# A change to a kernel

A Trainium2 kernel in raw Bass. Each change is traced through the code before it is run; then its result is given, and at the end why.

## The inputs

From the reference program:

~~~python
D_MODEL = 2048
BATCH = 1
SEQ = 256
DEPTH = 1
ATTN_WIDTH = D_MODEL // 2
SSM_WIDTH = D_MODEL - ATTN_WIDTH
HEAD_DIM = 128
N_HEADS = ATTN_WIDTH // HEAD_DIM
ROT_DIM = HEAD_DIM // 4
ROPE_THETA = 500000.0
DILATED_PATTERNS = ((128, 1), (512, 4), (2048, 16))
ATT_BLOCK = 128
SSM_GROUP = 16
N_SSM_GROUPS = SSM_WIDTH // SSM_GROUP
SSM_STATE = 64
DT_MIN = 1e-3
DT_MAX = 1e-1
D_FF = -(-8 * D_MODEL // (3 * 256)) * 256
IN_WIDTH = 3 * ATTN_WIDTH + SSM_WIDTH
RMS_EPS = 1e-6
N_MEM = 256
LRU_WIDTH = D_MODEL
LRU_BLOCKS = 16
LRU_BLOCK_DIM = LRU_WIDTH // LRU_BLOCKS
CONV_WIDTH = 4
LRU_C = 8.0
N_Q_HEADS = 16
N_KV_HEADS = 4
Q_GROUP = N_Q_HEADS // N_KV_HEADS
WINDOW = 128
BLOCK = 128
N_X_HEADS = 4
X_HEAD_DIM = D_MODEL // N_X_HEADS
D_FF_2 = 4 * D_MODEL
N_BRANCH = 3
ROPE_THETA_2 = 10000.0
EPS = 1e-6
SPLITS = (LRU_WIDTH, LRU_WIDTH, N_Q_HEADS * HEAD_DIM, N_KV_HEADS * HEAD_DIM,
          N_KV_HEADS * HEAD_DIM, N_X_HEADS * X_HEAD_DIM, N_BRANCH * D_MODEL)
def setup_inputs(seed=0):
    out = dict(first_inputs(seed))
    for name, value in second_inputs(seed + 1).items():
        if name != "x":
            out[name + "_2"] = value
    return out
def setup_inputs(seed=0):
    import zlib
    import numpy as np
    out = dict(_drawn_inputs(seed))
    spreads = {}
    factors = {'norm1_g': 5.095,
     'a_re': 200.0,
     'log_dt': 2.679,
     'b_re': 12.067,
     'b_im': 12.04,
     'c_re': 11.556,
     'c_im': 12.088,
     'b_glu': 8.0,
     'norm2_g': 2.972,
     'norm_mem_2': 6.925,
     'br_f_2': 200.0,
     'bi_f_2': 190.862,
     'br_b_2': 200.0,
     'bi_b_2': 193.295,
     'attn_sink_2': 176.576,
     'conv_b_2': 8.0,
     'wr_f_2': 4.773,
     'wi_f_2': 2.736,
     'wr_b_2': 4.746,
     'wi_b_2': 2.699,
     'a_im': 3.06,
     'w_br_attn_2': 3.225}
    for name, (base, spread) in spreads.items():
        noise = np.random.default_rng([zlib.crc32(name.encode()), seed]).standard_normal(out[name].shape)
        drawn = base * np.exp(spread * noise) if base else spread * noise
        out[name] = __import__('jax').numpy.asarray(drawn.astype(out[name].dtype))
    for name, factor in factors.items():
        out[name] = (out[name] * factor).astype(out[name].dtype)
    return out
~~~

## The kernel

This version passes the check below. Parts that the changes do not touch are left out, as marked.

~~~python
import math
from contextlib import ExitStack
import numpy as np
import concourse.bass as bass
from concourse import mybir
D = 2048
T = 256
P = 128
KT = D // P
AW = 1024
HD = 128
H1 = AW // HD
# ... lines 13 to 15 left out
UT = AW // P
# ... lines 17 to 35 left out
class At:
    def __init__(self, reg, k, c):
        self.reg, self.k, self.c = reg, k, c
    def __call__(self, mul=1, add=0):
        c = mul * self.c + add
        if self.reg is None:
            return c
        e = self.reg if mul * self.k == 1 else self.reg * (mul * self.k)
        return e + c if c > 0 else e - (-c) if c < 0 else e
    def plus(self, n):
        return At(self.reg, self.k, self.c + n)
    def before(self):
        return self.plus(-1)
    def times(self, n):
        return At(self.reg, self.k * n, self.c * n)
    def halved(self):
        return At(self.reg, self.k // 2, self.c // 2)
def wait(eng, sem, value):
    if not isinstance(value, int) or value > 0:
        eng.wait_ge(sem, value)
# ... lines 56 to 62 left out
        self.first, self.evacs = Gemm.bodies_before, Gemm.evacs_before
# ... lines 64 to 78 left out
def program(nc, A, out):
# ... lines 80 to 82 left out
    in_u = Gemm(A["w_in_u"], 2, unroll=2)
    in_qk = Gemm(A["w_in_qk"], 4, unroll=2)
    in_v = Gemm(A["w_in_v"], 2, unroll=2)
    mem_k = Gemm(A["w_mem_k"], 4, unroll=2)
# ... lines 87 to 104 left out
    with ctx:
        def sb(name, shape, dt=f32):
            return ctx.enter_context(nc.sbuf_tensor(name, shape, dt))
        def sem(name):
            return ctx.enter_context(nc.semaphore(name))
# ... lines 110 to 114 left out
        UH = sb("u_hi", [P, KT, T], f32r)
        UL = sb("u_lo", [P, KT, T], f32r)
        H = sb("residual", [P, KT, T])
        ZP = sb("projections", [P, 2 * KT, T])
        Q2 = sb("late", [P, 4096])
# ... lines 120 to 122 left out
        ones = sb("ones", [P, P])
# ... lines 124 to 126 left out
        rms = sb("rms", [P, 2, T])
# ... lines 128 to 130 left out
        consts = sb("consts", [P, 4])
# ... lines 132 to 134 left out
        row_cols = sb("row_cols", [P, 8])
# ... lines 136 to 157 left out
        mem_raw = [view(wk, 0, [4, T]), view(wk, 1024, [4, T]), ZP[:, 24:28, :], ZP[:, 28:32, :]]
        b_raw = [view(q2, 0, [PAIRS, 32]), view(q2, 1024, [PAIRS, 32])]
        b_bar = [view(q2, 2048, [PAIRS, 32]), view(q2, 3072, [PAIRS, 32])]
        h_rows = H[:, :, :].rearrange("p a t -> p (a t)").rearrange("p (n d) -> p n d", n=2)
# ... lines 162 to 166 left out
        stage_rows = ZP[:, 8:24, :].rearrange("p a t -> p (a t)").rearrange("p (n d) -> p n d", n=2)
# ... lines 168 to 194 left out
        in_scratch = nc.dram_tensor("in_scratch", [UT, P, 4, T], f32).ap()
# ... lines 196 to 198 left out
        bank_a = ctx.enter_context(nc.psum_tensor("bank_a", [P, 2, T], f32))
# ... lines 200 to 205 left out
        evac = [sem(f"evac{n}") for n in range(2)]
        x_in = [sem(f"x_in{n}") for n in range(4)]
        mem_in = [sem(f"mem_in{n}") for n in range(4)]
# ... lines 209 to 212 left out
        xl_done, mh_done, ml_done = sem("xl_done"), sem("mh_done"), sem("ml_done")
        stage_in, row_sq, in_root, ident_in = sem("stage_in"), sem("row_sq"), sem("in_root"), sem("ident_in")
        pool_link, dve_link, act_link = sem("pool_link"), sem("dve_link"), sem("act_link")
        hi_done, lo_done, mm_done = sem("hi_done"), sem("lo_done"), sem("mm_done")
        angle_in, theta_done, angle_done, bbar_done = sem("angle_in"), sem("theta_done"), sem("angle_done"), sem("bbar_done")
# ... lines 218 to 223 stand in the diff
        cs_in = sem("cs_in")
        qk_sin, rope_done, scores_done = sem("qk_sin"), sem("rope_done"), sem("scores_done")
# ... lines 226 to 244 left out
        ones_set = sem("ones_set")
# ... lines 246 to 261 stand in the diff
            sp.dma_start(vecs[:, :], A["vecs"]).then_inc(vecs_in, 16)
# ... lines 263 to 279 stand in the diff
                            sp.dma_start(H[:, 4 * j:4 * j + 4, :], A["x"][:, 4 * j:4 * j + 4, :]).then_inc(x_in[j], 16)
                        wait(sp, lo_done, b(SLOTS, SLOTS * g.first + j - RING + 1))
                        sp.dma_start(RAW[:, j % RING:j % RING + 1, 0:g.kt * GC],
                                     g.w[ix(b(2, j // UNITS)), j % UNITS].rearrange("a p n -> p a n"))\
                          .then_inc(raw_in[j % RING], 16)
# ... lines 285 to 291 stand in the diff
                                         .rearrange("a p n -> p (a n)")).then_inc(bias_in, 16)
            for n in range(8):
                sp.wait_ge(x_final, n + 1)
                cols = slice(512 * (n % 4), 512 * (n % 4) + 512)
                sp.dma_start(out[:, n // 4, cols], h_rows[:, n // 4, cols]).then_inc(stored, 16)
            sp.wait_ge(stored, 16 * 8)
        @block.tensor
        def _(pe):
# ... lines 300 to 362 left out
            def unit_pairs(g, b, j, rows_before, late=None):
# ... lines 364 to 389 left out
                weights_hi()
# ... lines 391 to 397 stand in the diff
                mm.then_inc(bu_done, 1)
            def ssm_out(q):
                wait(pe, h_done, q(4, 4))
                wait(pe, cs_in, q(16, 16))
                wait(pe, yt_done, q())
                for part in range(2):
                    for i in range(4):
                        mm = pe.matmul(bank_y[32 * i:32 * i + 32, 0, :], c_stage[:, part, 32 * i:32 * i + 32],
                                       state_h[i][:, part, :], start=part == 0, stop=part == 1)
# ... lines 407 to 413 stand in the diff
                if slot == 4:
                    ssm_in(q, 2 * half + 1)
# ... lines 416 to 441 left out
            def rows_spread(n):
                pe.wait_ge(row_diag, n + 1)
                pe.matmul(bank_a[:, 0, :], ones[:, :], rms[:, 1, :], start=True, stop=True).then_inc(row_spread, 1)
# ... lines 445 to 450 stand in the diff
                        mm = pe.transpose(bank[:, q % 2, n * P:(n + 1) * P], b_bar[n][:, 4 * q:4 * q + 4, :], ident[:, :])
                mm.then_inc(bt_done, 1)
            def residual_turned(c, before, source):
                if before:
                    pe.wait_ge(hg_done, c + 1)
                else:
                    pe.wait_ge(evac[0], out_ssm.evacs + c + 1)
                    pe.wait_ge(evac[1], out_ssm.evacs + c + 1)
                if c >= 2:
                    pe.wait_ge(res_lo, before + c - 1)
# ... lines 461 to 469 left out
            x, u = (XH, XL, 0), (UH, UL, 0)
            for b, _ in in_u.stretches(pe, peel=True):
                for j in range(SLOTS):
# ... lines 473 to 482 stand in the diff
                for j in range(SLOTS):
                    ssm(j, b, 0)
                    units(in_qk, b, j, x)
# ... lines 486 to 502 left out
            q7 = At(None, 0, 7)
            for b, _ in out_attn.stretches(pe, peel=True):
                for j in range(SLOTS):
# ... lines 506 to 514 stand in the diff
                        pe.wait_ge(oh_done, 2 * j + 2)
                    rows(out_attn, b, j, x, rows_before=True, late=late)
            ssm_out(q7)
# ... lines 518 to 621 left out
            def memory(slot, b):
                h, half = b.halved(), b.c % 2
# ... lines 624 to 692 left out
            for n, (up, down) in enumerate(ffn2):
                for b, _ in up.stretches(pe, peel=True):
                    for j in range(SLOTS):
                        if n == 0 and first_of(b):
                            if j == 0:
                                pe.wait_ge(y_sq, 8)
                                pe.wait_ge(evac[1], up.evacs)
# ... lines 700 to 702 left out
                                sum_turned(3)
# ... lines 704 to 712 stand in the diff
                        late = (up_lo, 8 * n + j + 1) if b() == 0 else None
# ... lines 714 to 725 left out
        def stream(eng, g, split, late, events, tail=None):
            for b, _ in g.stretches(eng, peel=True):
                for j in range(SLOTS):
                    split(g, b, j)
                    if j >= LAG:
                        events(j - LAG, b)
                    elif isinstance(b(), int) and b() == 0:
                        if late:
                            late[0](SLOTS - LAG + j, late[1])
                        if j == LAG - 1 and tail:
                            tail()
                    else:
                        events(SLOTS - LAG + j, b.before())
            return events, At(None, 0, g.bodies - 1)
        @block.scalar
        def _(act):
# ... lines 742 to 746 left out
            def upper(g, b, j):
                wait(act, raw_in[j % RING], b(32, 32 * g.first + 16 * (j // RING) + 16))
# ... lines 749 to 760 stand in the diff
                pass
            act.wait_ge(vecs_in, 16)
            act.activation(small[:, 0, :], vec("log_dt"), ACT.Exp).then_inc(angle_in, 1)
            def upper_and_x(g, b, j):
                if b() == 0 and j < 4:
                    act.wait_ge(x_in[j], 16)
                    for k in range(4 * j, 4 * j + 4):
                        ins = act.activation(XH[:, k, :], H[:, k, :], ACT.Copy, scale=vec("norm1", k, 1))
                    ins.then_inc(xh_done, 1)
# ... lines 770 to 785 stand in the diff
                link(act.activation(small[:, 7, :], small[:, 6, :], ACT.Abs))
                act.activation(small[:, 8, :], small[:, 6, :], ACT.Sin, scale=TWO_PI)
                act.activation(small[:, 9, :], small[:, 7, :], ACT.Sin, scale=-TWO_PI, bias=consts[:, 1:2])\
                   .then_inc(angle_done, 1)
            def tables_started():
# ... lines 791 to 820 stand in the diff
                act.wait_ge(made, first // 4 + 1)
                act.dma_start(in_scratch[first:first + 4, :, segment, :].rearrange("q p t -> p q t"),
                              parts[:, at + first:at + first + 4, :].bitcast(f32)).then_inc(out_done, 16)
            def tables(s, par):
                wait(act, frac_done, s(1, 1))
                act.activation(acyc, kcyc, ACT.Abs).then_inc(abs_done, 1)
                act.activation(sin_t[par], kcyc, ACT.Sin, scale=-TWO_PI)
                wait(act, abs_done, s(1, 1))
                act.activation(cos_t[par], acyc, ACT.Sin, scale=-TWO_PI, bias=consts[:, 1:2]).then_inc(trig_done, 1)
# ... lines 830 to 832 left out
            def attention(slot, h):
# ... lines 834 to 838 left out
                if slot == 6:
                    wait(act, nmax_done, h(1, 1))
                    for n in range(2):
                        ins = act.activation(probs[:, n, :], rot_tmp[:, n, :], ACT.Exp, scale=SCALE, bias=small[:, 20, n:n + 1],
                                             accum_out=small[:, 19, n:n + 1])
# ... lines 844 to 853 left out
            def upper_out(h):
                wait(act, pv_done, h(1, 1))
                act.activation(XH[:, ix(h()), :], bank_a[:, 0:1, :], ACT.Copy).then_inc(oh_done, 1)
            def qk_events(slot, b):
                ssm(slot, b, 0)
                if b() == 0 and slot == 0:
                    act.wait_ge(evac[1], in_u.evacs + 2)
                    input_upper(4)
                if b() == 0 and slot == 1:
# ... lines 863 to 878 stand in the diff
            def mem_k_events(slot, b):
# ... lines 880 to 888 left out
            def gelu_part(start, stop):
                act.wait_ge(yt_done, stop)
                link(act.activation(ZP[:, start:stop, :], ZP[:, start:stop, :], ACT.Gelu_apprx_tanh))
                act.activation(XH[:, UT + start:UT + stop, :], ZP[:, start:stop, :], ACT.Copy).then_inc(yh_done, 1)
            def out_attn_events(slot, b):
                if slot == 5 and b() in (1, 2):
# ... lines 895 to 913 stand in the diff
            late = stream(act, out_attn, upper, late, blocks(out_attn_events))
            def gelu_y():
                gelu_part(7, 8)
            def glu_events(slot, b):
                gidx, half = slot // 2, slot // 4
                if slot % 2 == 1:
                    act.wait_ge(mm_done, SLOTS * glu.first + slot + 1)
                    for n in range(2):
                        ins = act.activation(ZP[:, UT + 2 * gidx + n, :], GP[:, 2 * (gidx % 2) + n, 0:T], ACT.Sigmoid,
                                             bias=vec("b_glu", 2 * gidx + n, 1))
                    ins.then_inc(evac[gidx % 2], 1)
                if slot in (3, 7):
                    act.wait_ge(gated, half + 1)
# ... lines 927 to 929 left out
            def residual_hi(c, before, gain):
                act.wait_ge(res_turned, before + c + 1)
# ... lines 932 to 935 left out
            def row_square(source, sums, n, b, count):
                act.wait_ge(h_sq, count)
                act.activation(acc[:, :, :].rearrange("p a t -> p (a t)"), source[:, n, 512 * b:512 * b + 512], ACT.Square,
                               accum_out=sums[:, n, b:b + 1]).then_inc(h_sq, 1)
# ... lines 940 to 993 left out
            def lru_constants():
                link(act.activation(small[:, 0, :], vec("lam"), ACT.Abs))
                act.activation(small[:, 1, :], small[:, 0, :], ACT.Exp, scale=-1.0).then_inc(lam_exp, 1)
            done = 0
            for n, (up, down) in enumerate(ffn1):
                late = stream(act, up, upper, late, up_events(up, done), tail=last_residual_hi if n == 0 else None)
                late = stream(act, down, upper, late, down_after(up, done, last_down_events if n == 2 else nothing),
                              tail=(second_constants, lru_constants, None)[n])
# ... lines 1002 to 1004 left out
            def block_roots(slot):
                if slot == 0:
                    act.wait_ge(h_summed, 2)
# ... lines 1008 to 1014 stand in the diff
            def gelu_gate(b):
                wait(act, evac[0], b(1, lru_gate.evacs))
                wait(act, evac[1], b(1, lru_gate.evacs))
# ... lines 1018 to 1068 left out
            def local(slot, b):
                for n in range(2):
# ... lines 1071 to 1073 left out
                    if slot == 4 - 4 * n:
                        wait(act, nmax_done, h(1, H1 + 1))
                        for t in range(2):
                            act.activation(probs2[:, t, :], scores2[:, t, :], ACT.Exp, scale=SCALE, bias=small[:, 20, t:t + 1],
                                           accum_out=small[:, 19, t:t + 1])
# ... lines 1079 to 1096 left out
            def memory(slot, b):
                h, half = b.halved(), b.c % 2
# ... lines 1099 to 1223 left out
        def _(dve):
# ... lines 1225 to 1229 left out
            def lower(g, b, j):
# ... lines 1231 to 1234 left out
            def taken(g, b, slot):
                wait(dve, mm_done, b(SLOTS, SLOTS * g.first + slot + 1))
                return GP[:, 2 * (slot // 4):2 * (slot // 4) + 2, 0:T]
            def row(v):
                return v.unsqueeze(1).to_broadcast([P, 2, T])
            def row4(v):
                return v.unsqueeze(1).to_broadcast([P, 4, T])
# ... lines 1242 to 1288 left out
            def ssm_input_weights(first, stop):
                re, im = col(s_(13), 32), col(s_(14), 32)
                for n in range(first, stop):
                    if n == 0:
                        dve.wait_ge(b_in, 32)
                        tt(b_bar[0], b_raw[0], re, ALU.mult)
                    if n == 1:
                        tt(b_bar[1], b_raw[1], im, ALU.mult)
                    if n == 2:
                        tt(b_bar[0], b_bar[0], b_bar[1], ALU.subtract)
                    if n == 3:
                        tt(b_bar[1], b_raw[1], re, ALU.mult)
                    if n == 4:
                        tt(b_raw[0], b_raw[0], im, ALU.mult)
                    if n == 5:
                        dve.tensor_tensor(b_bar[1], b_bar[1], b_raw[0], ALU.add).then_inc(bbar_done, 1)
            def input_roots(n):
                dve.wait_ge(in_root, n + 1)
                dst = (rms_col[:, 0, :], row_cols[:, 6:8])[n]
                link(dve.reciprocal(dst, row_cols[:, 4 * n + 2:4 * n + 4]))
                dve.wait_ge(ident_in, 16)
                diagonal(dst).then_inc(row_diag, 1)
            def scaled_out(g, b, slot, dst):
                o = taken(g, b, slot)
                dve.tensor_tensor(dst, o, row(rms[:, 0, :]), ALU.mult).then_inc(evac[slot // 4], 1)
            def in_u_events(slot, b):
# ... lines 1315 to 1342 stand in the diff
                dve.wait_ge(uh_done, first // 4 + 1)
                dve.tensor_tensor(UL[:, UT + first:UT + first + 4, :], ZP[:, first:first + 4, :],
                                  UH[:, UT + first:UT + first + 4, :].bitcast(f32), ALU.subtract).then_inc(ul_done, 1)
            def fractions(s):
                wait(dve, cyc_done, s(1, 1))
                dve.scalar_tensor_tensor(kcyc, kcyc, MAGIC, fcyc, ALU.subtract, ALU.subtract).then_inc(frac_done, 1)
            def rotate_in(s, par):
                wait(dve, bu_done, s(1, 1))
                wait(dve, trig_done, s(1, 1))
                wait(dve, h_done, s())
                dve.tensor_tensor(prod_c, bank_b[:, :, :], row(cos_t[par]), ALU.mult)
                dve.tensor_tensor(prod_s, bank_b[:, :, :], row(sin_t[par]), ALU.mult).then_inc(pq_done, 1)
            def scan_and_rotate_out(s, par):
                wait(dve, gin_done, s(1, 1))
                decay = small[:, 3, ix(s())].to_broadcast([P, T])
                for n in range(2):
                    ins = dve.tensor_tensor_scan(state_g[:, n, :], decay, state_g[:, n, :], 0.0, ALU.mult, ALU.add)
                ins.then_inc(scan_done, 1)
                wait(dve, scan_done, s(1, 1))
                dve.tensor_tensor(prod_c, state_g, row(cos_t[par]), ALU.mult)
                dve.tensor_tensor(prod_s, state_g, row(sin_t[par]), ALU.mult).then_inc(pq2_done, 1)
# ... lines 1364 to 1403 left out
            def lower_out(h):
                wait(dve, oh_done, h(1, 1))
                dve.tensor_tensor(XL[:, ix(h()), :], bank_a[:, 0:1, :], XH[:, ix(h()), :].bitcast(f32), ALU.subtract)\
                   .then_inc(ol_done, 1)
            def qk_events(slot, b):
# ... lines 1409 to 1414 stand in the diff
                        ins = dve.scalar_tensor_tensor(UL[:, k, :], mem_raw[b()][:, k % 4, :], vec("mem", k, 1),
                                                       UH[:, k, :].bitcast(f32), ALU.mult, ALU.subtract)
# ... lines 1417 to 1426 left out
            def mem_out(g, slot, b, factor):
                p = slot // 4
                o = taken(g, b, slot)
                wait(dve, memkv_out[p], b(16, 16 * (g.first - mem_k.first)))
# ... lines 1431 to 1453 left out
            def residual_summed(g, b):
                o, cols = body_taken(g, b)
                for n in range(2):
                    dve.tensor_tensor(h_rows[:, n, cols], h_rows[:, n, cols], o[:, n, :], ALU.add).then_inc(evac[n], 1)
            def residual_lower(c, before, gain):
                dve.wait_ge(res_hi, before + c + 1)
# ... lines 1460 to 1469 left out
            def spread_copied(n):
                dve.wait_ge(row_spread, n + 1)
                link(dve.tensor_copy(rms[:, 0, :], bank_a[:, 0, :]))
            def out_attn_events(slot, b):
# ... lines 1474 to 1498 stand in the diff
            def y_lower():
                skip_added(At(None, 0, 7))
                lower_part(3, 7, 8)
            def glu_events(slot, b):
                if slot in (3, 7):
                    half = slot // 4
                    dve.wait_ge(evac[1], glu.evacs + half + 1)
                    t, y = slice(UT + 4 * half, UT + 4 * half + 4), slice(4 * half, 4 * half + 4)
                    dve.tensor_tensor(ZP[:, t, :], ZP[:, t, :], ZP[:, y, :], ALU.mult).then_inc(gated, 1)
                    dve.wait_ge(gh_done, half + 1)
                    dve.tensor_tensor(UL[:, y, :], ZP[:, t, :], UH[:, y, :].bitcast(f32), ALU.subtract).then_inc(gl_done, 1)
# ... lines 1510 to 1568 left out
            def last_down_events(slot, b):
                if isinstance(b(), int) and b() == 0:
                    last_of_up(slot, ffn1[2][0], ffn1[0][0].bodies + ffn1[1][0].bodies)
                if slot == 7:
# ... lines 1573 to 1576 left out
                    for n in range(2):
                        dve.wait_ge(evac[n], ffn1[2][1].evacs + b() + 1)
                        ins = dve.tensor_tensor(hg_rows[:, n, cols], h_rows[:, n, cols], final_row[:, cols], ALU.mult)
                    ins.then_inc(hg_done, 1)
                if slot == 2 and b() > 0:
# ... lines 1582 to 1588 stand in the diff
            late = stream(dve, out_attn, lower, late, blocks(out_attn_events))
            late = stream(dve, glu, lower, late, glu_events, tail=y_lower)
            late = stream(dve, out_ssm, lower, late, blocks(out_ssm_events))
# ... lines 1592 to 1614 left out
            for n, (up, down) in enumerate(ffn1):
                late = stream(dve, up, lower, late, up_events(up, done), tail=last_residual_lower if n == 0 else None)
                late = stream(dve, down, lower, late, last_down_events if n == 2 else down_events(up, down, done),
                              tail=(second_constants, lru_constants, None)[n])
# ... lines 1619 to 1621 left out
            def block_norms(slot):
# ... lines 1623 to 1627 left out
                if slot == 1:
                    dve.wait_ge(h_root, 2)
                    link(dve.reciprocal(row_cols[:, 2:4], row_cols[:, 2:4]))
# ... lines 1631 to 1637 stand in the diff
                if slot == 3:
                    spread_copied(3)
                    dve.memset(small[:, 23, 5:6], 0.0).then_inc(row_copied, 2)
# ... lines 1641 to 1854 left out
            def sum_root():
                dve.wait_ge(z_root, 1)
# ... lines 1857 to 1863 stand in the diff
                        sum_root()
                    if slot == 1 and not (isinstance(b(), int) and b() == 0):
                        clipped(g, b.before(), 1)
                    if slot == 3 and not (isinstance(b(), int) and b() == 0):
                        squared_lower(b.before(), 1, first)
# ... lines 1869 to 1875 stand in the diff
                    if slot == 7:
                        squared_lower(b, 0, first)
                return f
            def clipped(g, b, p):
                wait(dve, evac[p], b(1, g.evacs + 1))
                dve.scalar_tensor_tensor(up_space, up_space, 0.0, row(rms[:, 0, :]), ALU.max, ALU.mult).then_inc(scaled, 1)
            def squared_lower(b, p, first):
                wait(dve, up_hi, b(2, first + p + 1))
                t = ix(b(4, 2 * p), 2)
                dve.tensor_tensor(UL[:, t, :], up_square, UH[:, t, :].bitcast(f32), ALU.subtract).then_inc(up_lo, 1)
# ... lines 1886 to 1927 left out
        def _(pool):
# ... lines 1929 to 1937 left out
            def cycles(s):
                pool.tensor_tensor(fcyc, steps[:, :], small[:, 6, ix(s())].to_broadcast([P, T]), ALU.mult).then_inc(cyc_half, 1)
                wait(pool, cyc_half, s(1, 1))
                pool.tensor_tensor(kcyc, fcyc, consts[:, 2:3].to_broadcast([P, T]), ALU.add).then_inc(cyc_done, 1)
            def pair(q, i, last=False, last_but_one=False):
# ... lines 1943 to 1952 left out
                if not (last or last_but_one):
                    wait(pool, trig_done, s(1, 2))
                    cycles(s.plus(2))
# ... lines 1956 to 1961 stand in the diff
                pair(At(None, 0, 0), i)
            with pool.Fori(1, UT - 1) as r:
# ... lines 1964 to 2030 left out
    A = {}
# ... lines 2032 to 2103 left out
        A[name] = m.reshape(P, PAIRS, 32)
# ... lines 2105 to 2122 left out
~~~

## The check

Each version is built for the chip and then run in the instruction-level simulator with its race detector on. The run must end, and the outputs must be finite and agree with the reference within bounds. A version can fail by a data race, a semaphore race, a deadlock, NaN or inf, wrong values, a read of memory that it has not written, or a refusal by the build. The simulator fills memory that was never written with NaN and refuses most reads of bytes that still belong to an earlier tile.

## Change 1, to the kernel above

~~~diff
--- before.py
+++ after.py
@@ -218,6 +218,7 @@
         bt_done, parts_out, late_out, cyc_half = sem("bt_done"), sem("parts_out"), sem("late_out"), sem("cyc_half")
         bh_done, bl_done, uh_done, ul_done = sem("bh_done"), sem("bl_done"), sem("uh_done"), sem("ul_done")
         parts_in = [sem("parts_in0"), sem("parts_in1")]
+        first_parts = [sem("first_parts0"), sem("first_parts1")]
         cyc_done, frac_done, abs_done, trig_done = sem("cyc_done"), sem("frac_done"), sem("abs_done"), sem("trig_done")
         bu_done, pq_done, gin_done, scan_done = sem("bu_done"), sem("pq_done"), sem("gin_done"), sem("scan_done")
         pq2_done, h_done, y_done, yt_done = sem("pq2_done"), sem("h_done"), sem("y_done"), sem("yt_done")
@@ -246,16 +247,16 @@
         x_rows_in, final_in, rows_in, y_sq = sem("x_rows_in"), sem("final_in"), sem("rows_in"), sem("y_sq")
         h_sq, hg_done, res_turned, h_summed = sem("h_sq"), sem("hg_done"), sem("res_turned"), sem("h_summed")
         h_root, row_diag, row_spread, h_scaled = sem("h_root"), sem("row_diag"), sem("row_spread"), sem("h_scaled")
-        mix_var, mix_root, row_copied = sem("mix_var"), sem("mix_root"), sem("row_copied")
+        mix_var, row_copied, u_scaled = sem("mix_var"), sem("row_copied"), sem("u_scaled")
         y_summed, y_root, z_done, z_turned = sem("y_summed"), sem("y_root"), sem("z_done"), sem("z_turned")
         bias_in, merged_turned = sem("bias_in"), sem("merged_turned")
-        z_sq, z_root, z_diag, z_row = sem("z_sq"), sem("z_root"), sem("z_diag"), sem("z_row")
-        def parts_loaded(eng, q, i):
+        z_sq, z_root = sem("z_sq"), sem("z_root")
+        def parts_loaded(eng, q, i, landed):
             wait(eng, bu_done, q(4, i - 1))
             step = in_scratch[ix(q()), 32 * i:32 * i + 32]
             for p, segments in enumerate((slice(0, 3, 2), slice(1, 4, 2), slice(0, 4, 3))):
                 eng.dma_start(in_parts[32 * p:32 * p + 32, i % 2, :].bitcast(f32).rearrange("r (s t) -> r s t", s=2),
-                              step[:, :, segments, :].rearrange("a r s t -> (a r) s t")).then_inc(parts_in[i % 2], 16)
+                              step[:, :, segments, :].rearrange("a r s t -> (a r) s t")).then_inc(landed[i % 2], 16)
         block = ctx.enter_context(nc.Block())
         @block.sync
         def _(sp):
@@ -263,17 +264,13 @@
             first_tile = {in_qk: 0, in_v: 2, mem_k: 3, mem_v: 5}
             def next_parts(g, b, j):
                 q, half = b.halved().plus(first_tile[g]), b.c % 2
-                if j == 2 and g is in_qk and b() == 0:
-                    sp.wait_ge(parts_out, 64)
-                    parts_loaded(sp, q, 0)
-                    parts_loaded(sp, q, 1)
-                elif j == 1 and not (g is in_qk and b() == 0):
-                    parts_loaded(sp, q, 2 * half + 1)
+                if j == 5 and g is in_qk and b() == 1:
+                    sp.wait_ge(late_out, 64)
+                if j == 1 and not (g is in_qk and b() == 0):
+                    parts_loaded(sp, q, 2 * half + 1, parts_in)
                 if j == 5:
-                    parts_loaded(sp, q.plus(half), 2 - 2 * half)
+                    parts_loaded(sp, q.plus(half), 2 - 2 * half, parts_in)
             for g in stages:
-                if g is mem_k:
-                    sp.wait_ge(late_out, 32)
                 for b, _ in g.stretches(sp, peel=g in (in_u, in_qk, out_attn)):
                     for j in range(SLOTS):
                         if g is in_u and b() == 0 and j < 4:
@@ -285,7 +282,7 @@
                         if g in first_tile:
                             next_parts(g, b, j)
                         if g is out_attn and j % 4 == 2 and 2 * b() + j // 4 < 3:
-                            parts_loaded(sp, At(None, 0, 7), 2 * b() + j // 4 + 1)
+                            parts_loaded(sp, At(None, 0, 7), 2 * b() + j // 4 + 1, parts_in)
                         if g in branches and j == 4 and b.c % 2 == 0:
                             wait(sp, evac[1], b(1, g.evacs - 1))
                             sp.dma_start(bias_row[:, :], A["gate_bias_rows"][ix(b.halved()(1, 4 * branches.index(g)))]
@@ -391,7 +388,10 @@
                 weights_lo().then_inc(mm_done, 1)
             def ssm_in(q, i):
                 wait(pe, pq_done, q(4, i))
-                wait(pe, parts_in[i % 2], q(96, 48 * (i // 2 + 1)))
+                if i < 2 and isinstance(q(), int) and q() == 0:
+                    pe.wait_ge(first_parts[i], 48)
+                else:
+                    wait(pe, parts_in[i % 2], q(96, 48 * (i // 2)))
                 for n in range(2):
                     mm = pe.matmul(bank_b[:, n, :], in_parts[:, i % 2, n * P:(n + 1) * P], in_parts[:, i % 2, T:2 * T],
                                    start=True, stop=True)
@@ -407,7 +407,7 @@
                 mm.then_inc(y_done, 1)
             def ssm(slot, b, q0):
                 q, half = b.halved().plus(q0), b.c % 2
-                if slot == 0:
+                if slot == (2 if isinstance(b(), int) and b() == 0 and q0 == 0 else 0):
                     ssm_in(q, 2 * half)
                 if slot == 2 and not half and not (isinstance(q(), int) and q() == 0):
                     ssm_out(q.before())
@@ -445,6 +445,7 @@
             def input_weights_turned():
                 pe.wait_ge(ident_in, 16)
                 pe.wait_ge(bbar_done, 1)
+                pe.wait_ge(u_scaled, 1)
                 for q in range(UT):
                     bank = (bank_a, bank_s, bank_b, bank_y)[q // 2]
                     for n in range(2):
@@ -473,10 +474,10 @@
                     late = (xl_done, j + 1) if b() == 0 and j < 4 else None
                     if late:
                         pe.wait_ge(xh_done, j + 1)
-                    if b() == 0 and j == 6:
+                    if b() == 1 and j == 2:
                         pe.wait_ge(ones_set, 1)
                         rows_spread(0)
-                    if b() == 1 and j == 1:
+                    if b() == 1 and j == 4:
                         input_weights_turned()
                     units(in_u, b, j, x, late=late)
             for b, _ in in_qk.stretches(pe, peel=True):
@@ -506,9 +507,9 @@
                     if j % 4 == 0:
                         ssm_in(q7, 2 * b() + j // 4)
                     if b() == 0 and j == 1:
-                        ssm_out(q7.before())
                         turned(q7)
                     if b() == 0 and j == 2:
+                        ssm_out(q7.before())
                         pv(q7)
                     late = (ol_done, 2 * j + 2) if b() == 0 and j < 4 else None
                     if late:
@@ -704,9 +705,9 @@
                             if j < 4:
                                 pe.wait_ge(pre_lo, j + 1)
                             if j == 7:
-                                pe.wait_ge(z_diag, 1)
+                                pe.wait_ge(row_diag, 5)
                                 pe.wait_ge(pre_lo, 4)
-                                pe.matmul(bank_a[:, 0, :], ones[:, :], rms[:, 1, :], start=True, stop=True).then_inc(z_row, 1)
+                                pe.matmul(bank_a[:, 0, :], ones[:, :], rms[:, 1, :], start=True, stop=True).then_inc(row_spread, 1)
                         unit_pairs(up, b, j, rows_before=first_of(b))
                 for b, _ in down.stretches(pe, peel=True):
                     for j in range(SLOTS):
@@ -749,12 +750,13 @@
                 wait(act, mm_done, b(SLOTS, SLOTS * g.first + j - RING + 1))
                 act.activation(HI[:, j % RING, 0:g.kt * GC], RAW[:, j % RING, 0:g.kt * GC], ACT.Copy)\
                    .then_inc(hi_done, 1)
+            def row_squares(n, t):
+                act.wait_ge(stage_in, 32 * n + 32)
+                staged = (stage_rows, h_rows)[n]
+                act.activation(staged[:, t, :], staged[:, t, :], ACT.Square, accum_out=row_cols[:, 4 * n + t:4 * n + t + 1])\
+                   .then_inc(row_sq, 1)
             def row_roots(n):
-                act.wait_ge(stage_in, 32 * n + 32)
-                for t in range(2):
-                    ins = act.activation(stage_rows[:, t, :], stage_rows[:, t, :], ACT.Square, accum_out=row_cols[:, 4 * n + t:4 * n + t + 1])
-                ins.then_inc(row_sq, 1)
-                act.wait_ge(row_sq, n + 1)
+                act.wait_ge(row_sq, 2 * n + 2)
                 act.activation(row_cols[:, 4 * n + 2:4 * n + 4], row_cols[:, 4 * n:4 * n + 2], ACT.Sqrt, scale=1.0 / D, bias=consts[:, 0:1])\
                    .then_inc(in_root, 1)
             def nothing(slot, b):
@@ -770,16 +772,16 @@
                 upper(g, b, j)
                 if b() == 0 and j == 1:
                     act.dma_start(ident[:, :], A["ident"]).then_inc(ident_in, 16)
-                    rows_staged("x_rows")
+                    rows_staged("x_rows", stage_rows)
                 if b() == 0 and j == 2:
                     for n in range(2):
                         act.dma_start(b_raw[n], A[("b_re", "b_im")[n]]).then_inc(b_in, 16)
                     angles()
                 if b() == 0 and j == 3:
                     tables_started()
-            def rows_staged(name):
+            def rows_staged(name, staged):
                 for t in range(2):
-                    act.dma_start(stage_rows[:, t, :], A[name][:, t, :]).then_inc(stage_in, 16)
+                    act.dma_start(staged[:, t, :], A[name][:, t, :]).then_inc(stage_in, 16)
             def angles():
                 act.wait_ge(theta_done, 1)
                 act.activation(small[:, 3, :], small[:, 1, :], ACT.Exp)
@@ -791,30 +793,37 @@
                 act.dma_start(steps[:, :], A["steps"]).then_inc(tabs_in, 16)
                 act.dma_start(cos_sin[:, :, :], A["cos_sin"]).then_inc(tabs_in, 16)
                 act.dma_start(masks[:, 0, :], A["masks1"]).then_inc(tabs_in, 16)
-                for n in range(4):
-                    act.dma_start(mem_raw[n], A["mem"][:, 4 * n:4 * n + 4, :]).then_inc(mem_in[n], 16)
+            def mem_loaded(n):
+                act.dma_start(mem_raw[n], A["mem"][:, 4 * n:4 * n + 4, :]).then_inc(mem_in[n], 16)
             def in_u_events(slot, b):
-                if slot == 3 and b() == 0:
+                if slot in (3, 4) and b() == 0:
+                    row_squares(0, slot - 3)
+                if slot == 5 and b() == 0:
                     row_roots(0)
-                if slot == 5 and b() == 0:
-                    rows_staged("mem_rows")
-                if slot == 4 and b() == 1:
-                    row_roots(1)
                 if slot == 0 and b() == 1:
-                    act.wait_ge(evac[1], in_u.evacs + 1)
+                    act.wait_ge(u_scaled, 1)
                     input_upper(0)
                 if slot == 1 and b() == 1:
                     input_out(3, 8, 0, UH, parts_out, uh_done)
+                if slot == 4 and b() == 1:
                     act.wait_ge(bt_done, 1)
                     for n, bank in enumerate((bank_a, bank_s, bank_b, bank_y)):
                         ins = act.activation(UH[:, 2 * n:2 * n + 2, :], bank[:, :, :], ACT.Copy)
                     ins.then_inc(bh_done, 1)
                     act.wait_ge(bh_done, 1)
-                    act.dma_start(in_scratch[:, :, 0, :].rearrange("q p t -> p q t"), UH[:, 0:UT, :].bitcast(f32)).then_inc(parts_out, 16)
+                    weights_out(0, UH, slice(0, 1), parts_out)
                 if slot == 2 and b() == 1:
                     input_out(2, 8, 0, UL, parts_out, ul_done)
+                if slot == 5 and b() == 1:
                     act.wait_ge(bl_done, 1)
-                    act.dma_start(in_scratch[:, :, 1, :].rearrange("q p t -> p q t"), UL[:, 0:UT, :].bitcast(f32)).then_inc(parts_out, 16)
+                    weights_out(1, UL, slice(0, 1), parts_out)
+                    weights_out(0, UH, slice(1, UT), late_out)
+                    weights_out(1, UL, slice(1, UT), late_out)
+                if slot == 6 and b() == 1:
+                    tables(At(None, 0, 0), 0)
+            def weights_out(segment, parts, q, out_done):
+                act.dma_start(in_scratch[q, :, segment, :].rearrange("q p t -> p q t"), parts[:, q, :].bitcast(f32))\
+                   .then_inc(out_done, 16)
             def input_upper(first):
                 act.activation(UH[:, UT + first:UT + first + 4, :], ZP[:, first:first + 4, :], ACT.Copy).then_inc(uh_done, 1)
             def input_out(segment, at, first, parts, out_done, made):
@@ -863,16 +872,29 @@
                     input_out(3, 8, 4, UH, late_out, uh_done)
                 if b() == 0 and slot == 2:
                     input_out(2, 8, 4, UL, late_out, ul_done)
+                if b() == 0 and slot == 1:
+                    mem_loaded(0)
+                if b() == 0 and slot == 4:
+                    act.wait_ge(xl_done, 4)
+                    rows_staged("mem_rows", h_rows)
+                if b() == 1 and slot in (3, 4):
+                    row_squares(1, slot - 3)
+                if b() == 1 and slot == 5:
+                    row_roots(1)
+                if slot == 5 and b() < 3:
+                    mem_loaded(b() + 1)
                 if slot == 7:
                     act.wait_ge(parts_out, 64)
-                    if b() == 2:
-                        act.wait_ge(late_out, 32)
+                    act.wait_ge(late_out, 64)
                     act.wait_ge(mem_in[b()], 16)
                     for k in range(4 * b(), 4 * b() + 4):
                         ins = act.activation(UH[:, k, :], mem_raw[b()][:, k % 4, :], ACT.Copy, scale=vec("mem", k, 1))
                     ins.then_inc(mh_done, 1)
             def v_events(slot, b):
                 ssm(slot, b, 2)
+                if slot == 1 and b() == 0:
+                    for n in range(2):
+                        act.dma_start(h_rows[:, n, :], A["x_rows"][:, n, :]).then_inc(x_rows_in, 16)
             def mem_out(scratch, g, p, b):
                 wait(act, evac[p], b(1, g.evacs + 1))
                 act.dma_start(scratch[ix(b(2, p))].rearrange("a p k t -> p (a k) t"), mem_stage[p]).then_inc(memkv_out[p], 16)
@@ -895,19 +917,14 @@
                     gelu_part(*((0, 4), (4, 7))[b() - 1])
                 if slot == 0 and b() == 0:
                     turned(At(None, 0, 7))
-                if slot == 2 and b() == 0:
+                if slot == 4 and b() == 0:
                     upper_out(At(None, 0, 7))
                 if slot == 2 and b() < 3:
                     tables(At(None, 0, 29 + b()), (29 + b()) % 2)
                 if slot in (2, 4) and b() == 0:
                     mem_out(memv_scratch, mem_v, slot // 2 - 1, At(None, 0, 3))
-            def qk_tail():
-                act.wait_ge(xl_done, 4)
-                for n in range(2):
-                    act.dma_start(h_rows[:, n, :], A["x_rows"][:, n, :]).then_inc(x_rows_in, 16)
-                tables(At(None, 0, 0), 0)
             late = stream(act, in_u, upper_and_x, None, in_u_events)
-            late = stream(act, in_qk, upper, late, qk_events, tail=qk_tail)
+            late = stream(act, in_qk, upper, late, qk_events)
             late = stream(act, in_v, upper, late, v_events)
             late = stream(act, mem_k, upper, late, mem_k_events)
             late = stream(act, mem_v, upper, late, mem_v_events)
@@ -1008,7 +1025,7 @@
                     act.activation(row_cols[:, 2:4], row_cols[:, 0:2], ACT.Sqrt, scale=1.0 / D, bias=consts[:, 0:1]).then_inc(h_root, 1)
                 if slot == 1:
                     act.wait_ge(mix_var, 1)
-                    act.activation(row_cols[:, 6:8], row_cols[:, 4:6], ACT.Sqrt, scale=1.0 / D, bias=consts[:, 0:1]).then_inc(mix_root, 1)
+                    act.activation(row_cols[:, 6:8], row_cols[:, 4:6], ACT.Sqrt, scale=1.0 / D, bias=consts[:, 0:1]).then_inc(h_root, 1)
                 if slot in (3, 4):
                     n = slot - 3
                     act.activation(h_rows[:, n, :], hg_rows[:, n, :], ACT.Copy, scale=row_cols[:, 2 + n:3 + n]).then_inc(h_scaled, 1)
@@ -1315,28 +1332,34 @@
                 if b() == 0:
                     if slot == 1:
                         ssm_input()
-                    if slot == 2:
-                        ssm_input_weights(0, 1)
-                    if slot == 3:
-                        ssm_input_weights(1, 3)
+                    if slot in (3, 7):
+                        dve.tensor_copy(ZP[:, slot // 4 * 2:slot // 4 * 2 + 2, :], taken(in_u, b, slot))\
+                           .then_inc(evac[slot // 4], 1)
                     if slot == 4:
+                        ssm_input_weights(0, 2)
+                    if slot == 5:
+                        ssm_input_weights(2, 4)
+                    if slot == 6:
                         input_roots(0)
-                        ssm_input_weights(3, 4)
-                    if slot == 5:
-                        spread_copied(0)
-                        scaled_out(in_u, b, 3, ZP[:, 0:2, :])
                         ssm_input_weights(4, 5)
-                    if slot == 6:
+                    if slot == 7:
                         ssm_input_weights(5, 6)
                 if slot == 0 and b() == 1:
+                    spread_copied(0)
+                    for n in range(2):
+                        dve.wait_ge(evac[n], 1)
+                    dve.tensor_tensor(ZP[:, 0:4, :], ZP[:, 0:4, :], row4(rms[:, 0, :]), ALU.mult).then_inc(u_scaled, 1)
+                if slot == 1 and b() == 1:
                     input_lower(0)
-                if slot == 1 and b() == 1:
+                if slot == 5 and b() == 1:
+                    fractions(At(None, 0, 0))
+                if slot == 4 and b() == 1:
                     dve.wait_ge(bh_done, 1)
                     for n, bank in enumerate((bank_a, bank_s, bank_b, bank_y)):
                         t = slice(2 * n, 2 * n + 2)
                         ins = dve.tensor_tensor(UL[:, t, :], bank[:, :, :], UH[:, t, :].bitcast(f32), ALU.subtract)
                     ins.then_inc(bl_done, 1)
-                if slot == 7 or slot == 3 and b() == 1:
+                if slot in (3, 7) and b() == 1:
                     tile0 = 4 * b() + 2 * (slot // 4)
                     scaled_out(in_u, b, slot, ZP[:, tile0:tile0 + 2, :])
             def input_lower(first):
@@ -1409,6 +1432,8 @@
                 ssm(slot, b, 0)
                 if b() == 0 and slot == 1:
                     input_lower(4)
+                if b() == 1 and slot == 7:
+                    input_roots(1)
                 if slot == 7:
                     dve.wait_ge(mh_done, b() + 1)
                     for k in range(4 * b(), 4 * b() + 4):
@@ -1474,25 +1499,26 @@
                 s = At(None, 0, 28 + b())
                 if slot == 5 and b() in (1, 2):
                     lower_part(b(), *((0, 4), (4, 7))[b() - 1])
-                if slot == 0:
-                    rotate_in(s, b() % 2)
+                if slot == 0 and b() == 0:
+                    rotate_in(s, 0)
+                if slot == 4 and b() < 3:
+                    rotate_in(s.plus(1), (b() + 1) % 2)
+                if slot == 6 and b() < 3:
+                    scan_and_rotate_out(s.plus(1), (b() + 1) % 2)
                 if slot == 3 and b() == 0:
                     skip_added(At(None, 0, 6))
                 if slot in (1, 3) and b() == 0:
                     mem_v_out(slot // 2, At(None, 0, 3))
                 if slot == 1 and b() < 3:
                     fractions(s.plus(1))
-                if slot == 2:
-                    scan_and_rotate_out(s, b() % 2)
-                    if b() == 0:
-                        lower_out(At(None, 0, 7))
+                if slot == 2 and b() == 0:
+                    scan_and_rotate_out(s, 0)
+                if slot == 4 and b() == 0:
+                    lower_out(At(None, 0, 7))
                 if slot == 7:
                     if b() == 0:
                         dve.wait_ge(x_rows_in, 32)
                     residual_summed(out_attn, b)
-            def qk_tail():
-                fractions(At(None, 0, 0))
-                input_roots(1)
             def mem_stats():
                 spread_copied(1)
                 link(dve.tensor_copy(rms_col[:, 0, :], row_cols[:, 6:8]))
@@ -1582,7 +1608,7 @@
                     residual_lower(b() - 1, 4, "mix_pre")
             ssm_params()
             late = stream(dve, in_u, lower_and_x, None, in_u_events)
-            late = stream(dve, in_qk, lower, late, qk_events, tail=qk_tail)
+            late = stream(dve, in_qk, lower, late, qk_events)
             late = stream(dve, in_v, lower, late, v_events)
             late = stream(dve, mem_k, lower, late, mem_k_events, tail=mem_stats)
             late = stream(dve, mem_v, lower, late, mem_v_events)
@@ -1631,7 +1657,7 @@
                     tt(row_cols[:, 4:6], row_cols[:, 4:6], row_cols[:, 2:4], ALU.mult)
                     dve.tensor_tensor(row_cols[:, 4:6], row_cols[:, 4:6], row_cols[:, 2:4], ALU.mult).then_inc(mix_var, 1)
                 if slot == 2:
-                    dve.wait_ge(mix_root, 1)
+                    dve.wait_ge(h_root, 3)
                     link(dve.reciprocal(row_cols[:, 6:8], row_cols[:, 6:8]))
                     tt(rms_col[:, 0, :], row_cols[:, 6:8], row_cols[:, 2:4], ALU.mult)
                     diagonal(rms_col[:, 0, :]).then_inc(row_diag, 1)
@@ -1857,7 +1883,7 @@
                 link(dve.reciprocal(row_cols[:, 6:8], row_cols[:, 6:8]))
                 for n in range(2):
                     ins = dve.tensor_tensor(rms[:, 1, n * P:(n + 1) * P], ident[:, :], row_cols[:, 6 + n:7 + n].to_broadcast([P, P]), ALU.mult)
-                ins.then_inc(z_diag, 1)
+                ins.then_inc(row_diag, 1)
             def up2_events(g, first):
                 def f(slot, b):
                     if slot == 2 and first == 0 and isinstance(b(), int) and b() == 0:
@@ -1869,7 +1895,7 @@
                     if slot in (3, 7):
                         halves_added(b, slot, 2 * done + first, up_space, up_half)
                     if slot == 4 and first == 0 and isinstance(b(), int) and b() == 0:
-                        dve.wait_ge(z_row, 1)
+                        dve.wait_ge(row_spread, 5)
                         link(dve.tensor_copy(rms[:, 0, :], bank_a[:, 0, :]))
                     if slot == 5:
                         clipped(g, b, 0)
@@ -1956,6 +1982,9 @@
             pool.wait_ge(tabs_in, 48)
             pool.wait_ge(bt_done, 1)
             cycles(At(None, 0, 0))
+            pool.wait_ge(parts_out, 64)
+            for i in range(2):
+                parts_loaded(pool, At(None, 0, 0), i, first_parts)
             pool.wait_ge(trig_done, 1)
             cycles(At(None, 0, 1))
             for i in range(4):
~~~

### Trace

1. Hunks in order:
 - Semaphores: `first_parts` and `u_scaled` are new; `mix_root`, `z_diag` and `z_row` go.
 - `parts_loaded` takes its semaphore list. Pool loads tile 0's first two parts; SP loads the rest.
 - SP waits `late_out` 64 at in_qk body 1 instead of 32 before mem_k.
 - PE: `ssm_in` gets new thresholds, the first ssm_in moves to slot 2, `rows_spread(0)` and the weight transposes move later, `ssm_out(6)` moves to j=2.
 - ACT: squares are split, mem rows are staged in `h_rows`, `mem_loaded` is spread out, weight stores are split, `upper_out(7)` goes from slot 2 to 4, `qk_tail` goes.
 - DVE: in_u is copied raw, then scaled; out_attn's `rotate_in`, `scan_and_rotate_out` and `lower_out` move.
 - The removed names become counts: `row_diag` 5, `row_spread` 5, `h_root` 3.

2. Part thresholds. Can `ssm_in` consume stale parts? For q=0, i=0 and 1 it waits `first_parts[i]` 48, from three DMAs of 16 each. For q=0, i=2 it waits `parts_in[0]` 48, the first SP load on that list. For q=1, i=0 the value is 96, the second load. SP's overwrite for i=2 waits `bu_done` 1, which follows PE's read of part 0. Counts agree.

3. Do the scratch stores cover the loads? `parts_out` gets 16 from each `input_out` of first=0 and 16 from each `weights_out(..., slice(0, 1), parts_out)`, 64 in all, which Pool waits for. `late_out` gets two `weights_out` and two `input_out` of first=4, also 64. Tile 1's first load is SP j=5 of body 1, just after `sp.wait_ge(late_out, 64)`. Overwriting UH at in_qk slot 7 waits both 64s. Closed.

4. Pool and the tables. Pool does `cycles(0)` after `bt_done`, then waits `parts_out`, then `trig_done`. DVE `fractions(0)` needs only `cyc_done`; ACT stores weights at slots 4 and 5 and calls `tables` at slot 6. No cycle. bank_b is rewritten by the first `ssm_in` only after `parts_out` 64, which follows `bl_done`, so both readers of the transposes are finished.

5. in_u scaling. DVE copies GP to ZP[0:2] and ZP[2:4] at slots 3 and 7, giving each evac 1; at body 1 slot 0 it waits both and `row_spread` 1, scales four tiles, and increments `u_scaled`. ACT's `input_upper(0)` waits `u_scaled`. The PE transposes also wait for it, so bank_a has been read by then. PE reaches `rows_spread(0)` at unit 10 and needs DVE event 6: fine.

6. Rows. `row_sq` rises to 2 for n=0 and 4 for n=1; `row_roots` waits 2n+2. mem_rows enter H after `xl_done` 4; x_rows enter H in in_v, after `row_roots(1)` waited for both in-place squares. `input_roots(1)` at in_qk body 1 slot 7 waits `in_root` 2, and ACT supplies that at slot 5. mem_raw[0] is loaded at slot 1 and awaited at slot 7; later pieces load one body ahead. Where PE calls `rows_spread(1)` is left out.

7. out_attn, PE side. With `ssm_in(q7, 2 * b() + j // 4)` at j%4==0, body 0 runs i=0 at j=0 and i=1 at j=4. `mm.then_inc(bu_done, 1)` fires once per part: tile 7 part 0 makes 29, part 1 makes 30. Part 1 is issued by PE only after its j=3 work.
 In body 0 with j<4, `late = (ol_done, 2 * j + 2)`, with `pe.wait_ge(oh_done, 2 * j + 2)`. At j=3 both thresholds are 8. The body of `rows` is left out, but the late pair is passed to it for unit 3, ahead of unit 4's `ssm_in`.

8. out_attn, DVE side. `lower_out(h)` raises `ol_done` by one per head, so 8 needs `lower_out(At(None, 0, 7))`. That call now stands at `slot == 4 and b() == 0`. In the same event function, earlier in the text, stands `if slot == 4 and b() < 3: rotate_in(s.plus(1), ...)`. For b()=0, s=28, so this is `rotate_in(29)`, whose first line is `wait(dve, bu_done, s(1, 1))`, that is `bu_done` >= 30.

9. Could 30 be reached otherwise? The other tiles supply 28: in_qk 0–1, in_v 2, mem_k 3–4, mem_v 5–6. Tile 7's part 0 makes 29 at PE j=0. Only PE j=4 supplies the thirtieth.
 Could `blocks` reorder the two calls? It is left out, but both share one (slot, b) pair in one function, so any single call runs `rotate_in` first.
 Before the change `lower_out(7)` stood at slot 2 of block 0, and `rotate_in(29)` at slot 0 of block 1. The lowering therefore came before the wait.

10. Following the cycle: DVE stands at `bu_done` >= 30 before `lower_out(7)`. PE stands in unit 3 with `ol_done` at 7, needing 8. PE cannot reach j=4, so `bu_done` stays at 29. ACT's `upper_out(7)` at slot 4 needs only pv, so `oh_done` does reach 8; it does not help, because `ol_done` comes from DVE alone. The Trainium skill's PSUM page lists TensorE's matmuls as starting and completing in program order, and VectorE's queue as strict FIFO, so neither side can step over its blocked instruction.

11. Remaining places. DVE waits `h_root` 3 where ACT gives 2 from the first root and the mix root after it, if the first gives the 2 its reader waits; plausible with `h_root` 2 awaited at slot 1. `row_diag` 5 and `row_spread` 5 follow four spreads, of which index 3 is printed. `rotate_in(30)` at block 1 waits part 2 from PE body 1 j=0 and meets no `late`, which applies only to body 0, j<4.

12. Weighing: everything up to out_attn closes on printed lines. The cycle between DVE's `rotate_in(29)` and PE's `late` wait at j=3 is independent of timing, so the run is expected to stop in body 0 of out_attn, with DVE and PE waiting on each other. No earlier fault was found.

Verdict before the run: it deadlocks (chance of passing: 5 in 100).

### Result

The version deadlocked.

~~~text
DeadlockException: Deadlock detected!
simulate(): machine quiescent with 16 timeline(s) still parked — deadlock:
  Core 0: DVE waits for PE, PE waits for DVE.
  The program has branches, so an instruction said to be still to come may never run.
  Core 0: DVE is stuck at I-22413 (EventSemaphore, just before kernel.py:1376): bu_done (Sem156) is 29 and must be >= 30. PE I-6412 (Matmult, kernel.py:396) would add 1, but comes 6 instructions after I-6405, where PE is stuck; 2 more instructions would add to it.
  Core 0: PE is stuck at I-6405 (Matmult, kernel.py:332): ol_done (Sem181) is 7 and must be >= 8. DVE I-22417 (TensorTensor, kernel.py:1429) would add 1, but comes 3 instructions after I-22413, where DVE is stuck.
  Core 
~~~

## Trying a fix

Step 10 found this cycle: DVE I-22413 needs `bu_done` 30 but has 29, PE I-6405 needs `ol_done` 8 but has 7. The repair, with PE's order and waits left as they are, must run `lower_out(At(None, 0, 7))` before `rotate_in(29)`; slot 4 still matches ACT's `upper_out`. The message is cut at its end.

~~~diff
--- before.py
+++ after.py
@@ -1502,4 +1502,6 @@
                 if slot == 0 and b() == 0:
                     rotate_in(s, 0)
+                if slot == 4 and b() == 0:
+                    lower_out(At(None, 0, 7))
                 if slot == 4 and b() < 3:
                     rotate_in(s.plus(1), (b() + 1) % 2)
@@ -1514,6 +1516,4 @@
                 if slot == 2 and b() == 0:
                     scan_and_rotate_out(s, 0)
-                if slot == 4 and b() == 0:
-                    lower_out(At(None, 0, 7))
                 if slot == 7:
                     if b() == 0:
~~~

PE already passed `oh_done` 8 before its `ol_done` wait, so DVE can lower head 7 at once, PE leaves unit 3 and the thirtieth `bu_done` follows. No count changes. The remaining risk is a fault after body 0 of out_attn that the deadlock hid, such as the shared counts `h_root` 3, `row_diag` 5 and `row_spread` 5, or a race in left-out lines. That risk is smaller than the evidence for closure. Chance of passing: 85 in 100.

The patched version passed the check.

The run confirms that with `lower_out` ahead of `rotate_in` the kernel ends with right values in the simulator; the patched version was not run on a chip. The patch cures the fault and keeps both calls at slot 4; `rotate_in(29)` now comes after head 7's lowering, as PE's program order needs: part 1 of tile 7 stands behind the wait for `ol_done` 8. Moving `rotate_in(29)` back to slot 0 of block 1, together with `scan_and_rotate_out(29)` back to slot 2 of that block, would also break the cycle, but would give up part of the change. No run tested that.

## Why change 1 failed

The deciding rule comes from the code: an engine cannot reach an increment standing behind its own unmet wait. Before the change, `lower_out` at slot 2 of block 0 preceded `rotate_in(29)` at slot 0 of block 1, which protected these lines. A chip would hang too (not run); the skill's PSUM page has VectorE strict FIFO and matmuls in program order.

The trace in hindsight. The trace's forecast was right, by the real cause; steps 7 to 10 decided it. The message's "2 more instructions" are tile 7's parts 2 and 3.

Step 11's reading "ACT gives 2 from the first root" does not fit the printed root, which carries `.then_inc(h_root, 1)` and adds 1; the other increment must come from left-out lines. Its `row_diag` and `row_spread` counts also rested on left-out lines; the pass of the patched version settles these counts for the simulator. Step 7's body of `rows` was left out; the message confirms that PE stops on `ol_done`. Step 12 is false at "closes on printed lines": step 6 itself notes that PE's call of `rows_spread(1)` is left out.

To carry over. When a wait is moved earlier on an in-order engine or an increment later, list which increments now stand behind the wait, and check whether the engine that must satisfy it needs one of them first, directly or through a third engine, even within one slot of an event function.
